# Keeping the transposed V tiles in SBUF instead of a DRAM round trip, with the attention buffers laid out again and the start of the score loop rescheduled

A Trainium2 kernel in raw Bass, reviewed for correctness before it was run.

## The reference

~~~python
import jax, jax.numpy as jnp
from jax import lax
import numpy as np
D_MODEL = 1024
BATCH = 1
SEQ = 1024
DEPTH = 2
N_ATTN_HEADS = 8
HEAD_DIM = 64
ATTN_WIDTH = N_ATTN_HEADS * HEAD_DIM
CONV_CHANNELS = D_MODEL - ATTN_WIDTH
MIX_WIDTH = ATTN_WIDTH + CONV_CHANNELS
IN_PROJ_WIDTH = 3 * ATTN_WIDTH + 2 * CONV_CHANNELS
CONV_WIDTH = 31
DILATED_PATTERNS = ((128, 1), (512, 4), (2048, 16))
MAX_DILATION = 16
BLOCK = 128
ROPE_THETA = 10000.0
D_FF = 2816
FFN_CONV_WIDTH = 3
EPS = 1e-6
NEG_INF = -1e30
POS_OFFSET_MAX = 4096
kernel_name = "hybrid_dilated_attn_conformer_convffn"
def _rmsnorm(x, gain):
    xf = x.astype(jnp.float32)
    y = xf * lax.rsqrt(jnp.mean(xf * xf, axis=-1, keepdims=True) + EPS)
    return (y * gain.astype(jnp.float32)).astype(x.dtype)
def _layernorm(x, gain, bias):
    xf = x.astype(jnp.float32)
    mu = jnp.mean(xf, axis=-1, keepdims=True)
    var = jnp.mean(jnp.square(xf - mu), axis=-1, keepdims=True)
    y = (xf - mu) * lax.rsqrt(var + EPS)
    return (y * gain.astype(jnp.float32) + bias.astype(jnp.float32)).astype(x.dtype)
def _rope_tables(positions):
    inv_freq = ROPE_THETA ** (-jnp.arange(0, HEAD_DIM, 2, dtype=jnp.float32) / HEAD_DIM)
    ang = positions.astype(jnp.float32)[..., None] * inv_freq
    return jnp.cos(ang)[:, :, None, :], jnp.sin(ang)[:, :, None, :]
def _rope(t, cos, sin):
    x1, x2 = jnp.split(t.astype(jnp.float32), 2, axis=-1)
    return jnp.concatenate([x1 * cos - x2 * sin, x2 * cos + x1 * sin], axis=-1).astype(t.dtype)
def _causal_dwconv(u, kernel, bias):
    width, c = kernel.shape
    y = lax.conv_general_dilated(
        u, kernel[:, None, :].astype(u.dtype), window_strides=(1,),
        padding=[(width - 1, 0)], dimension_numbers=('NWC', 'WIO', 'NWC'),
        feature_group_count=c)
    return y + bias.astype(u.dtype)
def _dilated_branch(q, k, v, window, dilation):
    b, s, h, dh = q.shape
    span = window // dilation
    n_prev = -(-span // BLOCK)
    nb = s // (dilation * BLOCK)
    def split(t):
        return t.reshape(b, nb, BLOCK, dilation, h, dh)
    qb, kb, vb = split(q), split(k), split(v)
    def with_history(t):
        pad = ((0, 0), (n_prev, 0), (0, 0), (0, 0), (0, 0), (0, 0))
        tp = jnp.pad(t, pad)
        parts = [tp[:, n_prev - j: n_prev - j + nb] for j in range(n_prev, 0, -1)]
        return jnp.concatenate(parts + [t], axis=2)
    kk, vv = with_history(kb), with_history(vb)
    scores = jnp.einsum('bnqrhd,bnkrhd->bnrhqk', qb, kk,
                        preferred_element_type=jnp.float32) * (dh ** -0.5)
    n_keys = (n_prev + 1) * BLOCK
    qi = jnp.arange(BLOCK)[:, None]
    kj = jnp.arange(n_keys)[None, :]
    dist = qi + n_prev * BLOCK - kj
    band = (dist >= 0) & (dist <= span)
    blk = jnp.arange(nb)[:, None, None]
    valid = band[None] & (blk * BLOCK + kj[None] - n_prev * BLOCK >= 0)
    scores = jnp.where(valid[None, :, None, None], scores, NEG_INF)
    lse = jax.nn.logsumexp(scores, axis=-1)
    p = jnp.exp(scores - lse[..., None])
    o = jnp.einsum('bnrhqk,bnkrhd->bnqrhd', p.astype(v.dtype), vv)
    o = o.reshape(b, s, h, dh)
    lse = jnp.transpose(lse, (0, 1, 4, 2, 3)).reshape(b, s, h)
    return o, lse
def _dilated_attention(q, k, v):
    b, s, h, dh = q.shape
    unit = BLOCK * MAX_DILATION
    s_pad = -(-s // unit) * unit
    pad = ((0, 0), (0, s_pad - s), (0, 0), (0, 0))
    qp, kp, vp = jnp.pad(q, pad), jnp.pad(k, pad), jnp.pad(v, pad)
    outs, lses = [], []
    for window, dilation in DILATED_PATTERNS:
        o_i, lse_i = _dilated_branch(qp, kp, vp, window, dilation)
        outs.append(o_i)
        lses.append(lse_i)
    w = jax.nn.softmax(jnp.stack(lses, axis=0), axis=0)
    o = jnp.einsum('gbsh,gbshd->bshd', w, jnp.stack(outs, axis=0).astype(jnp.float32))
    return o[:, :s].astype(q.dtype)
def setup_inputs(seed: int = 0) -> dict:
    key = jax.random.key(seed)
    ks = jax.random.split(key, 18)
    f32 = jnp.float32
    nrm = lambda k, shape, scale: jax.random.normal(k, shape, f32) * scale
    x = jax.random.normal(ks[0], (BATCH, SEQ, D_MODEL), f32)
    offsets = jax.random.randint(ks[1], (BATCH, 1), 0, POS_OFFSET_MAX, dtype=jnp.int32)
    positions = (offsets + jnp.arange(SEQ, dtype=jnp.int32)[None, :]).astype(jnp.int32)
    return {
        "x": x,
        "positions": positions,
        "mix_norm_gain": 1.0 + nrm(ks[2], (DEPTH, D_MODEL), 0.02),
        "w_in": nrm(ks[3], (DEPTH, D_MODEL, IN_PROJ_WIDTH), D_MODEL ** -0.5),
        "q_norm_gain": 1.0 + nrm(ks[4], (DEPTH, HEAD_DIM), 0.02),
        "k_norm_gain": 1.0 + nrm(ks[5], (DEPTH, HEAD_DIM), 0.02),
        "conv_dw_kernel": nrm(ks[6], (DEPTH, CONV_WIDTH, CONV_CHANNELS), CONV_WIDTH ** -0.5),
        "conv_dw_bias": nrm(ks[7], (DEPTH, CONV_CHANNELS), 0.02),
        "conv_ln_gain": 1.0 + nrm(ks[8], (DEPTH, CONV_CHANNELS), 0.02),
        "conv_ln_bias": nrm(ks[9], (DEPTH, CONV_CHANNELS), 0.02),
        "w_out": nrm(ks[10], (DEPTH, MIX_WIDTH, D_MODEL), MIX_WIDTH ** -0.5),
        "ffn_norm_gain": 1.0 + nrm(ks[11], (DEPTH, D_MODEL), 0.02),
        "w_up": nrm(ks[12], (DEPTH, D_MODEL, 2 * D_FF), D_MODEL ** -0.5),
        "ffn_dw_kernel": nrm(ks[13], (DEPTH, FFN_CONV_WIDTH, 2 * D_FF), FFN_CONV_WIDTH ** -0.5),
        "ffn_dw_bias": nrm(ks[14], (DEPTH, 2 * D_FF), 0.02),
        "w_down": nrm(ks[15], (DEPTH, D_FF, D_MODEL), D_FF ** -0.5),
    }
def reference(x, positions, mix_norm_gain, w_in, q_norm_gain, k_norm_gain,
              conv_dw_kernel, conv_dw_bias, conv_ln_gain, conv_ln_bias, w_out,
              ffn_norm_gain, w_up, ffn_dw_kernel, ffn_dw_bias, w_down):
    b, s, _ = x.shape
    cos, sin = _rope_tables(positions)
    for layer in range(DEPTH):
        h = _rmsnorm(x, mix_norm_gain[layer])
        proj = h @ w_in[layer].astype(h.dtype)
        q, k, v, conv_in = jnp.split(
            proj, [ATTN_WIDTH, 2 * ATTN_WIDTH, 3 * ATTN_WIDTH], axis=-1)
        q = q.reshape(b, s, N_ATTN_HEADS, HEAD_DIM)
        k = k.reshape(b, s, N_ATTN_HEADS, HEAD_DIM)
        v = v.reshape(b, s, N_ATTN_HEADS, HEAD_DIM)
        q = _rope(_rmsnorm(q, q_norm_gain[layer]), cos, sin)
        k = _rope(_rmsnorm(k, k_norm_gain[layer]), cos, sin)
        attn = _dilated_attention(q, k, v).reshape(b, s, ATTN_WIDTH)
        a, g = jnp.split(conv_in, 2, axis=-1)
        u = a * jax.nn.sigmoid(g)
        u = _causal_dwconv(u, conv_dw_kernel[layer], conv_dw_bias[layer])
        u = jax.nn.silu(_layernorm(u, conv_ln_gain[layer], conv_ln_bias[layer]))
        mix = jnp.concatenate([attn, u], axis=-1)
        x = x + mix @ w_out[layer].astype(mix.dtype)
        h = _rmsnorm(x, ffn_norm_gain[layer])
        up = h @ w_up[layer].astype(h.dtype)
        up = _causal_dwconv(up, ffn_dw_kernel[layer], ffn_dw_bias[layer])
        gate, val = jnp.split(up, 2, axis=-1)
        x = x + (jax.nn.silu(gate) * val) @ w_down[layer].astype(h.dtype)
    return x
_drawn_inputs = setup_inputs
def setup_inputs(seed=0):
    import zlib
    import numpy as np
    out = dict(_drawn_inputs(seed))
    spreads = {}
    factors = {'mix_norm_gain': 3.887,
     'q_norm_gain': 8.0,
     'k_norm_gain': 8.0,
     'conv_ln_gain': 4.141,
     'conv_ln_bias': 4.359,
     'ffn_norm_gain': 2.908,
     'ffn_dw_bias': 2.895}
    for name, (base, spread) in spreads.items():
        noise = np.random.default_rng([zlib.crc32(name.encode()), seed]).standard_normal(out[name].shape)
        drawn = base * np.exp(spread * noise) if base else spread * noise
        out[name] = __import__('jax').numpy.asarray(drawn.astype(out[name].dtype))
    for name, factor in factors.items():
        out[name] = (out[name] * factor).astype(out[name].dtype)
    return out
~~~

## The kernel before

This version passed the check below.

Parts that the change does not touch are left out, as marked.

~~~python
from contextlib import ExitStack
import numpy as np
import concourse.bass as bass
import concourse.mybir as mybir
F32 = mybir.dt.float32
F32R = mybir.dt.float32r
I32 = mybir.dt.int32
ALU = mybir.AluOpType
ACT = mybir.ActivationFunctionType
AX = mybir.AxisListType
P = 128
D_MODEL = 1024
SEQ = 1024
DEPTH = 2
HEADS = 8
HEAD_DIM = 64
ATTN = HEADS * HEAD_DIM
CONV_CH = D_MODEL - ATTN
TAPS = 31
PATTERNS = ((128, 1), (512, 4), (2048, 16))
ROPE_THETA = 10000.0
D_FF = 2816
FFN_TAPS = 3
EPS = 1e-6
NEG = -1e30
SCALE = HEAD_DIM ** -0.5
KT = D_MODEL // P
TB = SEQ // P
BANK = 512
CT = CONV_CH // P
PAIRS = HEADS // 2
HALF = HEAD_DIM // 2
HPT = P // HALF
QKG = 2 * HEADS // HPT
FT = D_FF // P
GROUPS = FT // 2
U_CONV, U_QK, U_V = 0, 2, 2 * CT + 2 * QKG
U_OUT = U_V + PAIRS
U_FFN = U_OUT + KT
UNITS = U_FFN + 3 * FT
M_PROJ, M_SCORE = 0, U_OUT
M_OUT = M_SCORE + HEADS * TB
M_UP = M_OUT + 2 * KT
MM = M_UP + 2 * FT
STAT_B = 2 + QKG + 2
SMALL = 2 + QKG + 1
B_QK, B_MEAN, B_LN, B_NORM2 = 1, 1 + QKG, 2 + QKG, 3 + QKG
S_QK, S_LN, S_NORM2 = 1, 1 + QKG, 2 + QKG
SQ_ADDS = KT // 2 - 1
QK_STORES = 16 * 4 * HPT * QKG
STEPS = HEADS * TB
O_AT = 22
BLOCKS = (0, 7, 1, 6, 2, 5, 3, 4)
DOWN = GROUPS * KT
X_UPD = 2 * KT + DOWN
C_PAR = TAPS + 3
F_PAR = FFN_TAPS + 1
assert CT == QKG
TAPS_OWN, TAPS_NEXT, TAPS_LATE, TAPS_ATTN = range(1, 9), range(9, 18), range(18, 20), range(20, TAPS)
TAPS_AT = (1, 0, 1, 0, 1, 1, 1, 1)
assert HEADS * sum(TAPS_AT) >= CT * len(TAPS_ATTN)
def turn_schedule():
    fills = []
    for n in range(STEPS + 9):
        if 2 <= n < STEPS + 2:
            qb = BLOCKS[(n - 2) % TB]
            for a in range(0, qb + 1, 4):
                fills.append((n, "p", n - 2, a, min(a + 4, qb + 1)))
        for half in range(2):
            first = n - O_AT - 2 * half
            if first >= 0 and first % (2 * TB) == 0:
                fills.append((n, "o", first // (2 * TB), half, None))
    return fills
FILLS = turn_schedule()
PT = len(FILLS)
assert PT % 2 == 0
LAST_FILL = [max(i for i, f in enumerate(FILLS) if f[1] == "p" and f[2] == n) for n in range(STEPS)]
# ... lines 78 to 85 left out
def trunk(nc, xT, positions, weights, gains, qk_gains, conv_par, ffn_par, inv_freq, mask, outT):
    ctx = ExitStack()
    with ctx:
        def sb(name, shape, dt=F32, to=ctx):
            return to.enter_context(nc.sbuf_tensor(name, shape, dt))
        def sem(name):
            return ctx.enter_context(nc.semaphore(name))
# ... lines 93 to 111 left out
        row_sum = small[:, 0:2 * TB].rearrange("p (h b) -> p h b", h=2)
        row_rec = small[:, 2 * TB:3 * TB]
        neg_max = small[:, 3 * TB:3 * TB + 4]
        freq = small[:, 3 * TB + 4:3 * TB + 5]
        eps_ms = sb("eps_ms", [P, TB])
        q_first, k_hh_first, k_ll_first = (sb(n, [P, SEQ], F32R) for n in ("q_first", "k_hh_first", "k_ll_first"))
        mixer = ExitStack()
        y = sb("y", [P, CT, SEQ], to=mixer)
        u_pad = sb("u_pad", [P, CT, TAPS - 1 + SEQ], to=mixer)
        squares1 = [y[:, c, :] for c in range(CT)] + [u_pad[:, c, 0:SEQ] for c in range(CT)]
        proj = ExitStack()
        m2 = sb("m2", [P, SEQ], to=proj); m4 = sb("m4", [P, SEQ], to=proj)
        o1 = sb("o1", [P, SEQ], to=proj); o2 = sb("o2", [P, SEQ], to=proj)
        tg = sb("tg", [P, SEQ], to=proj); ta = sb("ta", [P, SEQ], to=proj)
        sa = sb("sa", [P, SEQ], to=proj); sb_ = sb("sb_", [P, SEQ], to=proj)
        v_raw = (o1, ta, tg, ta)
        y_sum = u_pad[:, 0, 0:SEQ]
# ... lines 129 to 131 left out
        rope_pattern = m2[:, SEQ - HPT * P:SEQ]
        proj.close()
        attn = ExitStack()
        q_st = [q_first[:], x_hi[:, PAIRS, :]]
        k_hh = [k_hh_first[:], x_hi[:, PAIRS + 1, :]]
        k_ll = [k_ll_first[:], x_hi[:, PAIRS + 2, :]]
        stored = [sb(f"stored{i}", [P, SEQ], to=attn) for i in range(3)]
        sc = [sb(f"sc{i}", [P, SEQ], to=attn) for i in range(3)]
        pT = [sb(f"pT{i}", [P, TB, P], to=attn) for i in range(2)]
        vp = [x_lo[:, PAIRS + i, :].bitcast(F32).rearrange("p (b c) -> p b c", b=TB) for i in range(2)]
        attn.close()
        mixer.close()
        ug = sb("ug", [P, FFN_TAPS - 1 + SEQ]); uv = sb("uv", [P, FFN_TAPS - 1 + SEQ])
        cg = sb("cg", [P, SEQ]); cv = sb("cv", [P, SEQ])
        sq = [sb(f"sq{i}", [P, SEQ])[:] for i in range(2)]
        squares2 = [cg[:], cv[:], sq[0], sq[1], ug[:, 2:], uv[:, 2:], cv[:], sq[0]]
        assert GROUPS % 2
        h_odd = [sb(f"h_{part}_odd", [P, 2, SEQ], F32R) for part in ("hi", "lo")]
        h_even = [sb(f"h_{part}_even", [P, 2, SEQ], F32R) for part in ("hi", "lo")]
        h_hi, h_lo = zip(h_even, h_odd)
        w_hi.append(sb("w_hi2", [P, 1024], F32R))
        w_lo.append(sb("w_lo2", [P, 1024], F32R))
        mm = [ctx.enter_context(nc.psum_tensor(f"mm{i}", [P, 2 * BANK], F32)) for i in range(2)]
        aux = [ctx.enter_context(nc.psum_tensor(f"aux{i}", [P, 2 * BANK], F32)) for i in range(2)]
        stat_b, stat_s = aux
        o_nat = rinv[:].rearrange("p (b c) -> p b c", b=TB)
        qk_scratch = nc.dram_tensor("qk_scratch", (2 * HEADS, 2, 2, HALF, SEQ), F32, kind="Internal").ap()
        v_scratch = nc.dram_tensor("v_scratch", (PAIRS, P, TB, P), F32, kind="Internal").ap()
        const_loaded = sem("const_loaded")
        positions_loaded = sem("positions_loaded")
        params_loaded = sem("params_loaded")
        x_loaded = [sem(f"x_loaded{t}") for t in range(KT)]
        raw_loaded = [sem(f"raw_loaded{i}") for i in range(2)]
        w_hi_ready = sem("w_hi_ready")
# ... lines 166 to 170 left out
        mm_read = sem("mm_read")
        statb_full = sem("statb_full"); statb_read = sem("statb_read")
        small_full = sem("small_full"); small_read = sem("small_read")
        pow_done = sem("pow_done")
# ... lines 175 to 181 left out
        qk_copied = sem("qk_copied"); qk_sqsum = sem("qk_sqsum")
        qk_roped = sem("qk_roped")
        y_summed = sem("y_summed")
        qk_hi = sem("qk_hi"); qk_lo = sem("qk_lo")
        qk_stored = sem("qk_stored")
        v_ready = sem("v_ready"); v_turn_full = sem("v_turn_full"); v_turned = sem("v_turned")
        v_stored = [sem(f"v_stored{t}") for t in range(PAIRS)]
        ln_centered = sem("ln_centered"); ln_sq = sem("ln_sq"); ln_added = sem("ln_added")
        ln_scaled = sem("ln_scaled"); ln_act = sem("ln_act"); ln_hi = sem("ln_hi"); mix_conv = sem("mix_conv")
        head_loaded = [sem(f"head_loaded{i}") for i in range(2)]
        v_loaded = [sem(f"v_loaded{i}") for i in range(2)]
        exp_done = sem("exp_done")
        pt_full = sem("pt_full")
        pt_read = [sem(f"pt_read{i}") for i in range(2)]
        step_done = sem("step_done")
        o_read = sem("o_read")
        o_hi = sem("o_hi"); o_split = sem("o_split")
# ... lines 199 to 203 left out
        N_PARAMS = 4
# ... lines 205 to 211 left out
        def raw_count(l, base, step=0, i=0):
            return (l * (UNITS // 2) + i * (step // 2) + (base // 2 + 1)) * 16
        def plain(eng):
            eng.sem_inc(waits_passed, 1)
        block = ctx.enter_context(nc.Block())
        @block.sync
        def _(sp):
# ... lines 219 to 230 left out
            for l in range(DEPTH):
# ... lines 232 to 237 left out
                def store_qk(g):
                    for part, tiles, done in ((0, (m2, m4), qk_hi), (1, (o1, o2), qk_lo)):
                        for n, o in enumerate(tiles):
                            sp.wait_ge(done, at(l, 2 * QKG, 1 + n, 2, g))
                            for h in range(HPT):
                                sp.dma_start(qk_scratch[g * HPT + h, part, n],
                                             o[h * HALF:(h + 1) * HALF, :]).then_inc(qk_stored, 16)
                def load_head(b, h):
                    def rows(which, *part):
                        src = qk_scratch[(which * HEADS + h,) + part]
                        return src.rearrange("n d s -> (n d) s" if part else "a n d s -> (a n d) s")
                    sp.dma_start(q_st[b].bitcast(F32), rows(0)).then_inc(head_loaded[b], 16)
                    for half in (slice(0, HEAD_DIM), slice(HEAD_DIM, P)):
                        sp.dma_start(k_hh[b][half, :].bitcast(F32), rows(1, 0)).then_inc(head_loaded[b], 16)
                        sp.dma_start(k_ll[b][half, :].bitcast(F32), rows(1, 1)).then_inc(head_loaded[b], 16)
                def load_v(b, pair):
                    sp.dma_start(vp[b], v_scratch[pair]).then_inc(v_loaded[b], 16)
                if l:
                    load_pair(0)
                with sp.Fori(0, 3) as n:
                    load_pair(2, 2, n)
                with sp.Fori(0, QKG - 1) as i:
                    load_pair(8, 4, i)
                    store_qk(i)
                    load_pair(10, 4, i)
                load_pair(20)
                sp.wait_ge(qk_stored, at(l, QK_STORES, 16 + QK_STORES // QKG * (QKG - 1)))
                load_head(0, 0)
                def store_v(t):
                    sp.wait_ge(v_turned, at(l, PAIRS, t + 1))
                    sp.dma_start(v_scratch[t], (sb_ if t % 2 else sa)[:].rearrange("p (b c) -> p b c", b=TB)
                                 ).then_inc(v_stored[t], 16)
                store_v(0)
                store_qk(QKG - 1)
                store_v(1)
                load(0, 22)
                sp.wait_ge(mm_full, at(l, MM, U_OUT))
                sp.wait_ge(v_stored[0], at(l, 16, 16))
                load_v(0, 0)
                store_v(2)
                store_v(3)
                load_head(1, 1)
                sp.wait_ge(v_stored[1], at(l, 16, 16))
                load_v(1, 1)
                for t in range(2, PAIRS):
                    sp.wait_ge(v_stored[t], at(l, 16, 16))
                plain(sp)
                load(1, 23)
                for h in range(2, HEADS):
                    sp.wait_ge(mm_full, at(l, MM, M_SCORE + (h - 1) * TB))
                    load_head(h % 2, h)
                    if h % 2 == 0 and h >= PAIRS:
                        pair = h // 2
                        sp.wait_ge(step_done, at(l, STEPS, (pair - 1) * 2 * TB))
                        load_v(pair % 2, pair)
                with sp.Fori(0, (UNITS - 24) // 2) as n:
                    load_pair(24, 2, n)
            for t in range(KT):
                sp.wait_ge(x_updated, DEPTH * X_UPD + t + 1)
                sp.dma_start(outT[t * P:(t + 1) * P, :], x[:, t, :]).then_inc(out_stored, 16)
            sp.wait_ge(out_stored, 16 * KT)
        @block.tensor
        def _(pe):
            pe.wait_ge(consts_ready, 3)
            plain(pe)
            def split_product(acc, w, operand, start, stop):
                wh, wl = w
# ... lines 305 to 311 left out
            for l in range(DEPTH):
# ... lines 313 to 331 left out
                def spread(wide, s0, b0, step=0, i=0):
                    pe.wait_ge(widened, at(l, SMALL, s0 + 1, step, i))
                    pe.wait_ge(statb_read, at(l, STAT_B, b0 + 1, step, i))
                    for b in range(TB):
                        last = pe.transpose(stat_b[:, b * P:(b + 1) * P], wide[:, b * P:(b + 1) * P], ident[:])
# ... lines 337 to 359 left out
                def rope_tables():
                    pe.wait_ge(rope_sin, 2)
                    pe.wait_ge(statb_read, 2)
                    pe.wait_ge(small_read, 2)
                    for acc, src in ((stat_b, rope_s), (stat_s, rope_c)):
# ... lines 365 to 387 left out
                spread(sb_, QKG, QKG)
                def turn_v(t):
                    pe.wait_ge(v_ready, at(l, PAIRS, t + 1))
                    if t == 0:
                        pe.wait_ge(small_read, at(l, SMALL, S_LN + 1))
                    else:
                        pe.wait_ge(v_turned, at(l, PAIRS, t))
                    src = v_raw[t]
                    for b in range(TB):
                        last = pe.transpose(stat_s[:, b * P:(b + 1) * P], src[:, b * P:(b + 1) * P], ident[:])
                    last.then_inc(v_turn_full, 1)
                turn_v(0)
                unit(0, 0, U_V + 2, U_V + 2)
                turn_v(1)
                unit(1, 1, U_V + 3, U_V + 3)
                turn_v(2)
                turn_v(3)
                pe.wait_ge(statb_read, at(l, STAT_B, B_MEAN + 1))
                pe.wait_ge(v_turned, at(l, PAIRS, PAIRS))
                plain(pe)
                def scores(n):
                    h, qb = n // TB, BLOCKS[n % TB]
                    b = h % 2
                    if n % TB == 0:
                        pe.wait_ge(head_loaded[b], at(l, 80 * HEADS // 2, 80 * (h // 2 + 1)))
                    pe.wait_ge(mm_read, at(l, MM, M_SCORE + n + 1))
                    keys = (qb // 2 + 1) * 2 * P
# ... lines 415 to 419 left out
                    last.then_inc(mm_full, 1)
                def turn(f):
                    n, kind, which, a, z = FILLS[f]
                    bank = stat_b[:, f % 2 * BANK:(f % 2 + 1) * BANK]
                    pe.wait_ge(pt_read[f % 2], at(l, PT // 2, f // 2 + 1))
                    if kind == "p":
                        if which < 2 and a == 0:
                            pe.wait_ge(v_stored[2 + which], at(l, 16, 16))
                        pe.wait_ge(exp_done, at(l, STEPS, which + 1))
                        blocks = [sc[which % 3][:, kb * P:(kb + 1) * P] for kb in range(a, z)]
                    else:
                        pe.wait_ge(o_read, at(l, HEADS, 2 * which + 4))
                        blocks = [o_nat[:, qb, :] for qb in range(a * 4, a * 4 + 4)]
                    for c, block_ in enumerate(blocks):
                        last = pe.transpose(bank[:, c * P:(c + 1) * P], block_, ident[:])
                    last.then_inc(pt_full, 1)
                def attend(n):
                    h, qb = n // TB, BLOCKS[n % TB]
                    b, hh = h // 2 % 2, h % 2
                    if n % (2 * TB) == 0:
                        pe.wait_ge(v_loaded[b], at(l, 16 * PAIRS // 2, 16 * (h // 4 + 1)))
                    if n % TB == 0:
                        pe.wait_ge(o_read, at(l, HEADS, h + 1))
                    for bank in range(2):
                        fills = [f for f in range(LAST_FILL[n] + 1) if f % 2 == bank]
                        pe.wait_ge(pt_read[bank], at(l, PT // 2, len(fills) + 1))
                    out = stat_s[:, hh * BANK + qb * HEAD_DIM:hh * BANK + (qb + 1) * HEAD_DIM]
                    for kb in range(qb + 1):
                        last = pe.matmul(out, pT[n % 2][:, kb, :], vp[b][:, kb, hh * HEAD_DIM:(hh + 1) * HEAD_DIM],
                                         start=kb == 0, stop=kb == qb)
                    last.then_inc(step_done, 1)
                for n in range(STEPS + 9):
                    if n < STEPS:
                        scores(n)
                    for f in range(PT):
                        if FILLS[f][0] == n and FILLS[f][1] == "p":
                            turn(f)
                    if 3 <= n < STEPS + 3:
                        attend(n - 3)
                    for f in range(PT):
                        if FILLS[f][0] == n and FILLS[f][1] == "o":
                            turn(f)
                def out_unit(u, k0, midway=None):
                    pe.wait_ge(weights_split, at(l, UNITS, U_OUT + u + 3))
                    for b in range(2):
                        if midway and b:
                            midway()
                        pe.wait_ge(mm_read, at(l, MM, M_OUT + 2 * u + b + 1))
# ... lines 468 to 480 left out
                last.then_inc(statb_full, 1)
                pe.wait_ge(o_split, at(l, 2 * PAIRS, 2 * PAIRS))
                out_unit(0, 0)
                def ln_sums():
                    pe.wait_ge(ln_added, at(l, CT - 1, CT - 1))
                    pe.wait_ge(o_read, at(l, HEADS, HEADS + 2))
                    sums((tg[:],), ones[:, 0:1], 1, S_LN)
                out_unit(1, 0, midway=ln_sums)
# ... lines 489 to 530 left out
                up(0, 3)
                pe.wait_ge(statb_read, at(l, STAT_B, B_NORM2 + 2))
                pe.wait_ge(small_read, at(l, SMALL, S_NORM2 + 2))
                plain(pe)
# ... lines 535 to 541 left out
        def _(act):
# ... lines 543 to 549 left out
            for l in range(DEPTH):
                def hi(slot, base, step=0, i=0):
                    raw = base % 2
                    act.wait_ge(raw_loaded[raw], raw_count(l, base, step, i))
                    act.activation(w_hi[slot][:], w_raw[raw][:], ACT.Copy).then_inc(w_hi_ready, 1)
                def unit_done(mbase, mstep=0, i=0):
                    act.wait_ge(mm_full, at(l, MM, mbase + 1, mstep, i))
# ... lines 557 to 562 left out
                def widen(wide, n, s0, step=0, i=0):
                    act.wait_ge(pow_done, at(l, SMALL, s0 + 1, step, i))
                    act.activation(wide[:].rearrange("p (g w) -> p g w", g=TB * n),
                                   small[:, 0:TB * n].unsqueeze(2).broadcast_to([P, TB * n, P // n]),
                                   ACT.Copy).then_inc(widened, 1)
                def split_x(norm, t, updates):
                    act.wait_ge(x_updated, at(l, X_UPD, updates + t + 1))
# ... lines 570 to 584 left out
                def read_rinv(b0):
                    act.wait_ge(statb_full, at(l, STAT_B, b0 + 1))
                    act.activation(rinv[:], stat_b[:], ACT.Copy).then_inc(statb_read, 1)
                def conv_gate(c):
                    act.wait_ge(gate_pre, at(l, CT, 1, 1, c))
# ... lines 590 to 594 left out
                def qk_read(half, mbase, i=0):
                    unit_done(mbase + half, 4, i)
                    act.activation((ta, tg)[half][:], mm[half][:], ACT.Copy)
                    act.activation((sa, sb_)[half][:], mm[half][:], ACT.Square).then_inc(qk_copied, 1)
                    hi(half, mbase + half + 2, 4, i)
                def qk_norm(i):
                    small_mean(TB * HPT, S_QK, HEAD_DIM, 1, i, eps=0.0)
                    widen(sb_, HPT, S_QK, 1, i)
                def qk_split(i):
                    for n, (m, o) in enumerate(((m2, o1), (m4, o2))):
                        act.wait_ge(qk_roped, at(l, 2 * QKG, 1 + n, 2, i))
                        act.activation(m[:].bitcast(F32R), o[:], ACT.Copy).then_inc(qk_hi, 1)
                small_mean(TB, 0, D_MODEL)
                unit_done(0)
# ... lines 609 to 622 left out
                with act.Fori(0, QKG - 1) as i:
                    unit_done(4, 4, i)
                    hi(0, 6, 4, i)
                    qk_norm(i)
                    unit_done(5, 4, i)
                    hi(1, 7, 4, i)
                    conv_gate(i + 1)
                    conv_first_tap(i + 1)
                    qk_split(i)
                    qk_read(0, 6, i)
                    qk_read(1, 6, i)
                def read_turned_v(t):
                    act.wait_ge(v_turn_full, at(l, PAIRS, t + 1))
                    if t >= 2:
                        act.wait_ge(v_stored[t - 2], at(l, 16, 16))
                    act.activation((sb_ if t % 2 else sa)[:], stat_s[:], ACT.Copy).then_inc(v_turned, 1)
                unit_done(U_V)
                hi(0, U_V + 2)
                qk_norm(QKG - 1)
                unit_done(U_V + 1)
                hi(1, U_V + 3)
                read_turned_v(0)
                qk_split(QKG - 1)
                unit_done(U_V + 2)
                hi(0, U_V + 4)
                read_turned_v(1)
                unit_done(U_V + 3)
                hi(1, U_V + 5)
                read_turned_v(2)
                read_turned_v(3)
                def exps(n):
                    h, qb = n // TB, BLOCKS[n % TB]
                    s = sc[n % 3][:, 0:(qb + 1) * P]
                    act.wait_ge(mm_read, at(l, MM, M_SCORE + n + 3))
                    if n % TB == 0:
                        act.wait_ge(o_read, at(l, HEADS, h + 1))
                    act.activation(s, s, ACT.Exp, bias=neg_max[:, n % 4:n % 4 + 1], scale=-1.0,
                                   accum_out=row_sum[:, h % 2, qb:qb + 1]).then_inc(exp_done, 1)
                def read_turn(f):
                    n, kind, which, a, z = FILLS[f]
                    act.wait_ge(pt_full, at(l, PT, f + 1))
                    bank = stat_b[:, f % 2 * BANK:(f % 2 + 1) * BANK]
                    if kind == "p":
                        if which >= 2:
                            act.wait_ge(step_done, at(l, STEPS, which - 1))
                        act.activation(pT[which % 2][:, a:z, :], bank[:, 0:(z - a) * P].rearrange(
                            "p (k q) -> p k q", q=P), ACT.Copy).then_inc(pt_read[f % 2], 1)
                    else:
                        act.activation(x_hi[:, which, a * BANK:(a + 1) * BANK], bank, ACT.Copy).then_inc(o_hi, 1)
                        act.activation(o_nat[:, a * 4:(a + 1) * 4, :], bank.rearrange("p (b c) -> p b c", c=P),
                                       ACT.Copy).then_inc(pt_read[f % 2], 1)
                for n in range(STEPS + 9):
                    for f in range(PT):
                        if FILLS[f][0] == n and FILLS[f][1] == "p":
                            read_turn(f)
                    if n < STEPS:
                        exps(n)
                    for f in range(PT):
                        if FILLS[f][0] == n and FILLS[f][1] == "o":
                            read_turn(f)
                def out_done(u):
                    unit_done(M_OUT + 2 * u + 1)
                    hi(u % 2, U_OUT + u + 2)
                for c in range(CT):
                    act.wait_ge(ln_centered, at(l, CT, c + 1))
                    if c >= 2:
                        act.wait_ge(ln_added, at(l, CT - 1, max(1, c - 2)))
                    act.activation((sa, sb_)[c % 2][:], y[:, c, :], ACT.Square).then_inc(ln_sq, 1)
                out_done(0)
                small_mean(TB, S_LN, CONV_CH)
                widen(sb_, 1, S_LN)
                out_done(1)
                read_rinv(B_LN)
                for c in range(CT):
                    act.wait_ge(ln_scaled, at(l, CT, c + 1))
                    act.activation(y[:, c, :], y[:, c, :], ACT.Silu, bias=cpar[:, l * CT + c, TAPS + 2:TAPS + 3],
                                   scale=cpar[:, l * CT + c, TAPS + 1:TAPS + 2]).then_inc(ln_act, 1)
                out_done(2)
                for c in range(CT):
                    act.wait_ge(ln_act, at(l, CT, c + 1))
                    act.activation(x_hi[:, PAIRS + c, :], y[:, c, :], ACT.Copy).then_inc(ln_hi, 1)
                out_done(3)
                out_done(4)
# ... lines 706 to 725 left out
                def up(g, n, j=0, ahead=True):
# ... lines 727 to 740 left out
                    else:
                        act.wait_ge(hidden_f32, at(l, FT, t + 1, 4, j))
                        act.activation(h_hi[g % 2][:, n // 2, :], cv[:], ACT.Copy).then_inc(hidden_hi, 1)
                for n in range(4):
                    up(0, n, ahead=n < 3)
# ... lines 746 to 754 left out
        def _(dve):
# ... lines 756 to 796 left out
            for l in range(DEPTH):
                def lo(slot, base, step=0, i=0):
                    dve.wait_ge(w_hi_ready, at(l, UNITS, base + 1, step, i))
                    dve.tensor_tensor(w_lo[slot][:], w_raw[base % 2][:], w_hi[slot][:].bitcast(F32),
# ... lines 801 to 836 left out
                else:
# ... lines 838 to 846 left out
                    add_square(KT - 1, squares1, 0)
                def taps(c, which):
                    for j in which:
                        dve.scalar_tensor_tensor(y[:, c, :], u_pad[:, c, j:j + SEQ], cpar[:, l * CT + c, j:j + 1],
# ... lines 851 to 855 left out
                def conv_gate(c, mbase, i=0):
                    dve.wait_ge(qk_stored, at(l, QK_STORES, 16, QK_STORES // QKG, i))
                    scaled(o2[:], 1, mbase, 4, i)
                    dve.drain().then_inc(gate_pre, 1)
# ... lines 860 to 873 left out
                def qk_norm(i):
                    dve.wait_ge(statb_full, at(l, STAT_B, 2, 1, i))
                    dve.scalar_tensor_tensor(ta[:], ta[:], qkg[:, l * QKG + i, 0:1], stat_b[:], ALU.mult, ALU.mult)
                    dve.scalar_tensor_tensor(tg[:], tg[:], qkg[:, l * QKG + i, 1:2], stat_b[:], ALU.mult,
                                             ALU.mult).then_inc(statb_read, 1)
                    dve.drain()
                def qk_rope(i, read_v=None):
                    dve.wait_ge(qk_stored, at(l, QK_STORES, 16, QK_STORES // QKG, i))
                    dve.tensor_tensor(o1[:], ta[:], cos[:], ALU.mult)
                    dve.tensor_tensor(m2[:], tg[:], sin[:], ALU.mult)
# ... lines 884 to 891 left out
                def qk_split(i):
                    for n, (m, o) in enumerate(((m2, o1), (m4, o2))):
                        dve.wait_ge(qk_hi, at(l, 2 * QKG, 1 + n, 2, i))
                        dve.tensor_tensor(o[:].bitcast(F32R), o[:], m[:], ALU.subtract).then_inc(qk_lo, 1)
                dve.wait_ge(statb_read, at(l, STAT_B, 2))
                dve.memset(u_pad[:, :, 0:TAPS - 1], 0.0)
                dve.wait_ge(params_loaded, 16 * N_PARAMS)
# ... lines 899 to 906 left out
                if l == 0:
                    dve.wait_ge(rope_full, 1)
                    dve.tensor_copy(sin[:], stat_b[:]).then_inc(rope_ready, 1)
                    dve.tensor_copy(cos[:], stat_s[:]).then_inc(rope_ready, 1)
                dve.wait_ge(rope_ready, 2)
                plain(dve)
# ... lines 913 to 927 left out
                taps(CT - 1, TAPS_NEXT[:4])
                dve.wait_ge(qk_stored, at(l, QK_STORES, 16 + QK_STORES // QKG * (QKG - 1)))
                v_read(0)
                lo(0, U_V + 2)
                taps(CT - 1, TAPS_NEXT[4:])
                qk_norm(QKG - 1)
                lo(1, U_V + 3)
                dve.wait_ge(v_turn_full, at(l, PAIRS, 1))
                qk_rope(QKG - 1, read_v=lambda: v_read(1))
                qk_split(QKG - 1)
                v_read(2)
                lo(0, U_V + 4)
                for c in range(CT // 2):
                    taps(c, TAPS_LATE)
                dve.wait_ge(v_turn_full, at(l, PAIRS, 2))
                v_read(3)
                lo(1, U_V + 5)
                for c in range(CT // 2, CT):
                    taps(c, TAPS_LATE)
                def add_mask(n):
                    keys = (BLOCKS[n % TB] + 1) * P
                    dve.wait_ge(mm_full, at(l, MM, M_SCORE + n + 1))
                    if n == 0:
                        dve.wait_ge(qk_stored, at(l, QK_STORES, QK_STORES + 16))
                    if n >= 3:
                        dve.wait_ge(pt_full, at(l, PT, LAST_FILL[n - 3] + 1))
                    plain(dve)
                    dve.tensor_tensor_reduce(sc[n % 3][:, 0:keys], mm[n % 2][:, 0:keys],
                                             logcount[:, SEQ - keys:SEQ], -SCALE, 3e38, ALU.add, ALU.min,
                                             neg_max[:, n % 4:n % 4 + 1]).then_inc(mm_read, 1)
                def read_turn(f):
                    n, kind, which, a, z = FILLS[f]
                    if kind == "p":
                        return
                    fills = [g for g in range(f + 1) if g % 2 == f % 2]
                    dve.wait_ge(pt_read[f % 2], at(l, PT // 2, len(fills) + 1))
                    out = (slice(None), which, slice(a * BANK, (a + 1) * BANK))
                    dve.tensor_tensor(x_lo[out], rinv[:, a * BANK:(a + 1) * BANK], x_hi[out].bitcast(F32),
                                      ALU.subtract)
                    dve.drain().then_inc(o_split, 1)
                def read_out(h):
                    hh = h % 2
                    dve.wait_ge(step_done, at(l, STEPS, (h + 1) * TB))
                    dve.reciprocal(row_rec, row_sum[:, hh, :])
                    dve.drain()
                    dve.tensor_tensor(o_nat[:, :, hh * HEAD_DIM:(hh + 1) * HEAD_DIM],
                                      stat_s[:, hh * BANK:(hh + 1) * BANK].rearrange("p (b c) -> p b c", b=TB),
                                      row_rec.unsqueeze(2).broadcast_to([P, TB, HEAD_DIM]),
                                      ALU.mult).then_inc(o_read, 1)
                attn_taps = [(c, j) for c in range(CT) for j in TAPS_ATTN]
                for n in range(STEPS + 9):
                    if n < STEPS:
                        add_mask(n)
                        for c, j in [attn_taps.pop(0) for _ in range(min(TAPS_AT[n % TB], len(attn_taps)))]:
                            ch = c
                            dve.scalar_tensor_tensor(y[:, ch, :], u_pad[:, ch, j:j + SEQ],
                                                     cpar[:, l * CT + ch, j:j + 1], y[:, ch, :], ALU.mult, ALU.add)
                            done = dve.drain()
                            if j == TAPS_ATTN[-1]:
                                done.then_inc(conv_y, 1)
                    for f in range(PT):
                        if FILLS[f][0] == n:
                            read_turn(f)
                    if n >= 11 and (n - 11) % TB == 0:
                        read_out((n - 11) // TB)
                def out_add(u):
                    for b in range(2):
                        add_to_x(u % 4 * 2 + b, mm[b], mm_full, mm_read, M_OUT + 2 * u + b, MM)
                dve.wait_ge(statb_full, at(l, STAT_B, B_MEAN + 1))
                for c in range(CT):
                    dve.scalar_tensor_tensor(y[:, c, :], stat_b[:], -1.0 / CONV_CH, y[:, c, :], ALU.mult,
                                             ALU.add).then_inc(ln_centered, 1)
                dve.drain().then_inc(statb_read, 1)
                for u in range(2):
                    out_add(u)
                    lo(u % 2, U_OUT + 2 + u)
                dve.wait_ge(statb_read, at(l, STAT_B, B_LN + 2))
                for c in range(CT):
                    dve.tensor_tensor(y[:, c, :], y[:, c, :], rinv[:], ALU.mult).then_inc(ln_scaled, 1)
# ... lines 1007 to 1030 left out
                dve.drain()
                dve.wait_ge(statb_read, at(l, STAT_B, B_NORM2 + 2))
                def up(g, n, j=0, ahead=True, between=()):
                    f, q, t = up_unit(g, n), 4 * g + n, 2 * g + n // 2
# ... lines 1035 to 1080 left out
        def _(pool):
# ... lines 1082 to 1095 left out
            for l in range(DEPTH):
# ... lines 1097 to 1108 left out
                with pool.Fori(0, QKG) as i:
                    pool.wait_ge(qk_copied, at(l, 2 * QKG, 2, 2, i))
                    pool.tensor_tensor(sa[:], sa[:], sb_[:], ALU.add).then_inc(qk_sqsum, 1)
                    pool.wait_ge(small_read, at(l, SMALL, S_QK + 2, 1, i))
                    by_head = small[:].rearrange("p (b h) -> p b h", h=HPT)
# ... lines 1114 to 1151 left out
def kernel(x, positions, mix_norm_gain, w_in, q_norm_gain, k_norm_gain, conv_dw_kernel, conv_dw_bias, conv_ln_gain,
# ... lines 1153 to 1182 left out
    ins = {
        "xT": a["x"][0].T, "positions": a["positions"].reshape(SEQ), "weights": weights, "gains": gains,
        "qk_gains": qk, "conv_par": conv_par, "ffn_par": ffn_par, "inv_freq": np.tile(freq, HPT)[:, None],
# ... lines 1186 to 1189 left out
    aps = {k: nc.dram_tensor(k, v.shape, mybir.dt.from_np(v.dtype), kind="ExternalInput").ap() for k, v in ins.items()}
    out = nc.dram_tensor("outT", (D_MODEL, SEQ), F32, kind="ExternalOutput").ap()
# ... lines 1192 to 1195 left out
~~~

## The change

The transposed V of all four head pairs now stays in SBUF (`v_home` is `sa`, `sb_`, a new `v_third`, and `v_fourth` in the attention scope), so `v_scratch`, its stores and loads and their semaphores disappear. The score and probability tiles are placed again over the dead projection tiles, so that the first two score rows need not wait for the last Q/K store. The last V transpose, one weight split and four convolution taps move into the attention loop, so that scoring starts earlier.

~~~diff
--- before.py
+++ after.py
@@ -57,9 +57,9 @@
 F_PAR = FFN_TAPS + 1
 assert CT == QKG
 TAPS_OWN, TAPS_NEXT, TAPS_LATE, TAPS_ATTN = range(1, 9), range(9, 18), range(18, 20), range(20, TAPS)
 TAPS_AT = (1, 0, 1, 0, 1, 1, 1, 1)
-assert HEADS * sum(TAPS_AT) >= CT * len(TAPS_ATTN)
+assert HEADS * sum(TAPS_AT) >= CT * len(TAPS_ATTN) + CT // 2 * len(TAPS_LATE)
 def turn_schedule():
     fills = []
     for n in range(STEPS + 9):
         if 2 <= n < STEPS + 2:
@@ -114,8 +114,9 @@
         neg_max = small[:, 3 * TB:3 * TB + 4]
         freq = small[:, 3 * TB + 4:3 * TB + 5]
         eps_ms = sb("eps_ms", [P, TB])
         q_first, k_hh_first, k_ll_first = (sb(n, [P, SEQ], F32R) for n in ("q_first", "k_hh_first", "k_ll_first"))
+        v_third = sb("v_third", [P, SEQ])
         mixer = ExitStack()
         y = sb("y", [P, CT, SEQ], to=mixer)
         u_pad = sb("u_pad", [P, CT, TAPS - 1 + SEQ], to=mixer)
         squares1 = [y[:, c, :] for c in range(CT)] + [u_pad[:, c, 0:SEQ] for c in range(CT)]
@@ -134,12 +135,14 @@
         attn = ExitStack()
         q_st = [q_first[:], x_hi[:, PAIRS, :]]
         k_hh = [k_hh_first[:], x_hi[:, PAIRS + 1, :]]
         k_ll = [k_ll_first[:], x_hi[:, PAIRS + 2, :]]
-        stored = [sb(f"stored{i}", [P, SEQ], to=attn) for i in range(3)]
-        sc = [sb(f"sc{i}", [P, SEQ], to=attn) for i in range(3)]
+        v_fourth = sb("v_fourth", [P, SEQ], to=attn)
         pT = [sb(f"pT{i}", [P, TB, P], to=attn) for i in range(2)]
-        vp = [x_lo[:, PAIRS + i, :].bitcast(F32).rearrange("p (b c) -> p b c", b=TB) for i in range(2)]
+        sc = [sb(f"sc{i}", [P, SEQ], to=attn) for i in (2, 0, 1)]
+        sc = sc[1:] + sc[:1]
+        v_home = [sa[:], sb_[:], v_third[:], v_fourth[:]]
+        vp = [v.rearrange("p (b c) -> p b c", b=TB) for v in v_home]
         attn.close()
         mixer.close()
         ug = sb("ug", [P, FFN_TAPS - 1 + SEQ]); uv = sb("uv", [P, FFN_TAPS - 1 + SEQ])
         cg = sb("cg", [P, SEQ]); cv = sb("cv", [P, SEQ])
@@ -155,9 +158,8 @@
         aux = [ctx.enter_context(nc.psum_tensor(f"aux{i}", [P, 2 * BANK], F32)) for i in range(2)]
         stat_b, stat_s = aux
         o_nat = rinv[:].rearrange("p (b c) -> p b c", b=TB)
         qk_scratch = nc.dram_tensor("qk_scratch", (2 * HEADS, 2, 2, HALF, SEQ), F32, kind="Internal").ap()
-        v_scratch = nc.dram_tensor("v_scratch", (PAIRS, P, TB, P), F32, kind="Internal").ap()
         const_loaded = sem("const_loaded")
         positions_loaded = sem("positions_loaded")
         params_loaded = sem("params_loaded")
         x_loaded = [sem(f"x_loaded{t}") for t in range(KT)]
@@ -184,13 +186,11 @@
         y_summed = sem("y_summed")
         qk_hi = sem("qk_hi"); qk_lo = sem("qk_lo")
         qk_stored = sem("qk_stored")
         v_ready = sem("v_ready"); v_turn_full = sem("v_turn_full"); v_turned = sem("v_turned")
-        v_stored = [sem(f"v_stored{t}") for t in range(PAIRS)]
         ln_centered = sem("ln_centered"); ln_sq = sem("ln_sq"); ln_added = sem("ln_added")
         ln_scaled = sem("ln_scaled"); ln_act = sem("ln_act"); ln_hi = sem("ln_hi"); mix_conv = sem("mix_conv")
         head_loaded = [sem(f"head_loaded{i}") for i in range(2)]
-        v_loaded = [sem(f"v_loaded{i}") for i in range(2)]
         exp_done = sem("exp_done")
         pt_full = sem("pt_full")
         pt_read = [sem(f"pt_read{i}") for i in range(2)]
         step_done = sem("step_done")
@@ -249,10 +249,8 @@
                     sp.dma_start(q_st[b].bitcast(F32), rows(0)).then_inc(head_loaded[b], 16)
                     for half in (slice(0, HEAD_DIM), slice(HEAD_DIM, P)):
                         sp.dma_start(k_hh[b][half, :].bitcast(F32), rows(1, 0)).then_inc(head_loaded[b], 16)
                         sp.dma_start(k_ll[b][half, :].bitcast(F32), rows(1, 1)).then_inc(head_loaded[b], 16)
-                def load_v(b, pair):
-                    sp.dma_start(vp[b], v_scratch[pair]).then_inc(v_loaded[b], 16)
                 if l:
                     load_pair(0)
                 with sp.Fori(0, 3) as n:
                     load_pair(2, 2, n)
@@ -262,35 +260,17 @@
                     load_pair(10, 4, i)
                 load_pair(20)
                 sp.wait_ge(qk_stored, at(l, QK_STORES, 16 + QK_STORES // QKG * (QKG - 1)))
                 load_head(0, 0)
-                def store_v(t):
-                    sp.wait_ge(v_turned, at(l, PAIRS, t + 1))
-                    sp.dma_start(v_scratch[t], (sb_ if t % 2 else sa)[:].rearrange("p (b c) -> p b c", b=TB)
-                                 ).then_inc(v_stored[t], 16)
-                store_v(0)
                 store_qk(QKG - 1)
-                store_v(1)
                 load(0, 22)
                 sp.wait_ge(mm_full, at(l, MM, U_OUT))
-                sp.wait_ge(v_stored[0], at(l, 16, 16))
-                load_v(0, 0)
-                store_v(2)
-                store_v(3)
                 load_head(1, 1)
-                sp.wait_ge(v_stored[1], at(l, 16, 16))
-                load_v(1, 1)
-                for t in range(2, PAIRS):
-                    sp.wait_ge(v_stored[t], at(l, 16, 16))
                 plain(sp)
                 load(1, 23)
                 for h in range(2, HEADS):
                     sp.wait_ge(mm_full, at(l, MM, M_SCORE + (h - 1) * TB))
                     load_head(h % 2, h)
-                    if h % 2 == 0 and h >= PAIRS:
-                        pair = h // 2
-                        sp.wait_ge(step_done, at(l, STEPS, (pair - 1) * 2 * TB))
-                        load_v(pair % 2, pair)
                 with sp.Fori(0, (UNITS - 24) // 2) as n:
                     load_pair(24, 2, n)
             for t in range(KT):
                 sp.wait_ge(x_updated, DEPTH * X_UPD + t + 1)
@@ -400,12 +380,8 @@
                 unit(0, 0, U_V + 2, U_V + 2)
                 turn_v(1)
                 unit(1, 1, U_V + 3, U_V + 3)
                 turn_v(2)
-                turn_v(3)
-                pe.wait_ge(statb_read, at(l, STAT_B, B_MEAN + 1))
-                pe.wait_ge(v_turned, at(l, PAIRS, PAIRS))
-                plain(pe)
                 def scores(n):
                     h, qb = n // TB, BLOCKS[n % TB]
                     b = h % 2
                     if n % TB == 0:
@@ -422,10 +398,10 @@
                     n, kind, which, a, z = FILLS[f]
                     bank = stat_b[:, f % 2 * BANK:(f % 2 + 1) * BANK]
                     pe.wait_ge(pt_read[f % 2], at(l, PT // 2, f // 2 + 1))
                     if kind == "p":
-                        if which < 2 and a == 0:
-                            pe.wait_ge(v_stored[2 + which], at(l, 16, 16))
+                        if which == 0:
+                            pe.wait_ge(statb_read, at(l, STAT_B, B_MEAN + 1))
                         pe.wait_ge(exp_done, at(l, STEPS, which + 1))
                         blocks = [sc[which % 3][:, kb * P:(kb + 1) * P] for kb in range(a, z)]
                     else:
                         pe.wait_ge(o_read, at(l, HEADS, 2 * which + 4))
@@ -434,11 +410,11 @@
                         last = pe.transpose(bank[:, c * P:(c + 1) * P], block_, ident[:])
                     last.then_inc(pt_full, 1)
                 def attend(n):
                     h, qb = n // TB, BLOCKS[n % TB]
-                    b, hh = h // 2 % 2, h % 2
-                    if n % (2 * TB) == 0:
-                        pe.wait_ge(v_loaded[b], at(l, 16 * PAIRS // 2, 16 * (h // 4 + 1)))
+                    b, hh = h // 2, h % 2
+                    if n == 0:
+                        pe.wait_ge(v_turned, at(l, PAIRS, PAIRS))
                     if n % TB == 0:
                         pe.wait_ge(o_read, at(l, HEADS, h + 1))
                     for bank in range(2):
                         fills = [f for f in range(LAST_FILL[n] + 1) if f % 2 == bank]
@@ -450,8 +426,11 @@
                     last.then_inc(step_done, 1)
                 for n in range(STEPS + 9):
                     if n < STEPS:
                         scores(n)
+                    if n == 0:
+                        turn_v(3)
+                        plain(pe)
                     for f in range(PT):
                         if FILLS[f][0] == n and FILLS[f][1] == "p":
                             turn(f)
                     if 3 <= n < STEPS + 3:
@@ -632,11 +611,9 @@
                     qk_read(0, 6, i)
                     qk_read(1, 6, i)
                 def read_turned_v(t):
                     act.wait_ge(v_turn_full, at(l, PAIRS, t + 1))
-                    if t >= 2:
-                        act.wait_ge(v_stored[t - 2], at(l, 16, 16))
-                    act.activation((sb_ if t % 2 else sa)[:], stat_s[:], ACT.Copy).then_inc(v_turned, 1)
+                    act.activation(v_home[t], stat_s[:], ACT.Copy).then_inc(v_turned, 1)
                 unit_done(U_V)
                 hi(0, U_V + 2)
                 qk_norm(QKG - 1)
                 unit_done(U_V + 1)
@@ -646,11 +623,9 @@
                 unit_done(U_V + 2)
                 hi(0, U_V + 4)
                 read_turned_v(1)
                 unit_done(U_V + 3)
-                hi(1, U_V + 5)
                 read_turned_v(2)
-                read_turned_v(3)
                 def exps(n):
                     h, qb = n // TB, BLOCKS[n % TB]
                     s = sc[n % 3][:, 0:(qb + 1) * P]
                     act.wait_ge(mm_read, at(l, MM, M_SCORE + n + 3))
@@ -662,8 +637,10 @@
                     n, kind, which, a, z = FILLS[f]
                     act.wait_ge(pt_full, at(l, PT, f + 1))
                     bank = stat_b[:, f % 2 * BANK:(f % 2 + 1) * BANK]
                     if kind == "p":
+                        if which == 0:
+                            act.wait_ge(qk_stored, at(l, QK_STORES, QK_STORES + 16))
                         if which >= 2:
                             act.wait_ge(step_done, at(l, STEPS, which - 1))
                         act.activation(pT[which % 2][:, a:z, :], bank[:, 0:(z - a) * P].rearrange(
                             "p (k q) -> p k q", q=P), ACT.Copy).then_inc(pt_read[f % 2], 1)
@@ -676,8 +653,12 @@
                         if FILLS[f][0] == n and FILLS[f][1] == "p":
                             read_turn(f)
                     if n < STEPS:
                         exps(n)
+                    if n == 0:
+                        read_turned_v(3)
+                    if n == 2:
+                        hi(1, U_V + 5)
                     for f in range(PT):
                         if FILLS[f][0] == n and FILLS[f][1] == "o":
                             read_turn(f)
                 def out_done(u):
@@ -940,15 +921,12 @@
                 for c in range(CT // 2):
                     taps(c, TAPS_LATE)
                 dve.wait_ge(v_turn_full, at(l, PAIRS, 2))
                 v_read(3)
-                lo(1, U_V + 5)
-                for c in range(CT // 2, CT):
-                    taps(c, TAPS_LATE)
                 def add_mask(n):
                     keys = (BLOCKS[n % TB] + 1) * P
                     dve.wait_ge(mm_full, at(l, MM, M_SCORE + n + 1))
-                    if n == 0:
+                    if n == 2:
                         dve.wait_ge(qk_stored, at(l, QK_STORES, QK_STORES + 16))
                     if n >= 3:
                         dve.wait_ge(pt_full, at(l, PT, LAST_FILL[n - 3] + 1))
                     plain(dve)
@@ -973,12 +951,14 @@
                     dve.tensor_tensor(o_nat[:, :, hh * HEAD_DIM:(hh + 1) * HEAD_DIM],
                                       stat_s[:, hh * BANK:(hh + 1) * BANK].rearrange("p (b c) -> p b c", b=TB),
                                       row_rec.unsqueeze(2).broadcast_to([P, TB, HEAD_DIM]),
                                       ALU.mult).then_inc(o_read, 1)
-                attn_taps = [(c, j) for c in range(CT) for j in TAPS_ATTN]
+                attn_taps = [(c, j) for c in range(CT) for j in (TAPS_ATTN if c < CT // 2 else range(18, TAPS))]
                 for n in range(STEPS + 9):
                     if n < STEPS:
                         add_mask(n)
+                        if n == 3:
+                            lo(1, U_V + 5)
                         for c, j in [attn_taps.pop(0) for _ in range(min(TAPS_AT[n % TB], len(attn_taps)))]:
                             ch = c
                             dve.scalar_tensor_tensor(y[:, ch, :], u_pad[:, ch, j:j + SEQ],
                                                      cpar[:, l * CT + ch, j:j + 1], y[:, ch, :], ALU.mult, ALU.add)
~~~

## The check

The check is the build for the chip, then a run in the instruction-level simulator with its race detector on. The run must end, and the outputs must be finite and agree with the reference within bounds. The ways it can end:

A. it passes
B. a data race: two accesses to the same memory (SBUF, PSUM or DRAM) that nothing orders, a PSUM bank conflict among them
C. a semaphore race: a wait that different increments can meet, or an increment or clear that is not ordered with a wait and can change what the wait sees
D. deadlock or hang: instructions wait on each other for ever, whether the build finds the cycle, the simulator stops, or the run times out
E. NaN or inf turns up in an output or on the way
F. wrong values: finite, but they differ from the reference by more than the check allows
G. a read of memory that was never written or still holds another tile's data, or an access out of bounds
H. the build refuses the kernel: no space, an operand or instruction that the hardware rules do not allow, or a check of the builder such as low-precision accumulation
I. the chip stops the program with an error

## The review, before the run

**Layout.** `proj` allocates m2, m4, o1, o2, tg, ta, sa, sb_ in order, and `attn` starts again at the same address. The old `stored0..2` covered m2, m4 and o1, and the old `sc0` covered o2. The new map is:
- `v_fourth` = m2
- pT0 = m4, pT1 = o1
- sc[2] = o2, sc[0] = tg, sc[1] = ta (after the list rotation)
- sa and sb_ stay live as V

**m2, m4, o1, o2 against `store_qk(QKG - 1)`.** These four tiles are sources of the last group's 16 DMAs, and those DMAs increment only `qk_stored`. The full count is `QK_STORES + 16` = 1040 in layer 0; the wait for the first three groups is 784.
- sc[2] on o2: DVE waits at `n == 2` before its first write. Safe.
- pT0 and pT1: ACT waits `qk_stored` under `if which == 0` in `read_turn`, at n = 2. Safe.
- `v_fourth` on m2: ACT writes it in `read_turned_v(3)`, placed after `exps(0)` at n = 0. Its only direct wait is `act.wait_ge(v_turn_full, at(l, PAIRS, t + 1))`. This comes two steps before ACT's own `qk_stored` wait.

**Can the m2 write be ordered indirectly?**
- `exps(0)` waits for `add_mask(0)`, which no longer waits for `qk_stored`; that wait moved to n = 2.
- `turn_v(3)` waits for `v_ready` 4 and `v_turned` 3. `v_read(2)` and `v_read(3)` write tg and ta, which are not stored tiles. Part of `v_read` is not shown, but it has no need of the full store count.
- `scores(0)` waits for `head_loaded[0]`, but SP issues `load_head(0, 0)` before `store_qk(QKG - 1)`.
- ACT's weight waits up to then concern units up to 20, also loaded before that store.

No visible path leads from completion of the m2 reads to ACT's overwrite. The old code wrote nothing to m2 during attention, and its DVE waited for the full store at n = 0. This is an unordered DMA read against an ACT write. It deserves the least trust. In time the store probably finishes long before, so values may be right, but a race detector goes by ordering.

**ta and tg.** `turn_v(2)` reads tg before `scores(0)`; `add_mask(0)` waits for that score. `turn_v(3)` reads ta before `scores(1)`; `add_mask(1)` waits for score 1, and PE completes in order. Safe.

**sa, sb_, v_third.** V is read until the last `attend`. The LN squares into sa and sb_ follow `ln_centered`, which follows PE sums issued after the loop. `v_third` has no other user. Safe.

**PSUM.** `turn_v(3)` waits `v_turned` 3 before refilling `stat_s`, and `attend(0)` waits `v_turned` 4. The first `turn` waits `statb_read` at `B_MEAN + 1` before overwriting `stat_b`. Safe.

**Progress.** ACT runs hi(1, 21) after `exps(2)`; DVE runs its lo after `add_mask(3)`. SP's `load(1, 23)` waits for that split, with nothing circular: score 3 and `exps(2)` do not need it. Heads 4 to 7 need group 3 in `qk_scratch`; their loads wait on scores that follow DVE's n = 2 wait. Safe.

**Taps.** 2·11 + 2·13 = 48 taps; 8·6 = 48 slots, so the list empties and `conv_y` still gets four increments. Each channel keeps its tap order.

**Layout and numerics.** V has the same [position, block, channel] form as through DRAM, still fp32. No uninitialised V is read, since all four turns precede `attend(0)`.

**Space.** `v_third` adds 4 KiB per partition for the whole kernel. A rough sum of the tiles gives about 220 KiB against 224 KiB active. The old kernel was already near 216 KiB, so this probably fits, but part of the list is hidden.

Chances: A 12%, B 76%, C 2%, D 2%, E 0.5%, F 1%, G 1%, H 5%, I 0.5%.

Forecast: B.

## The result

The version failed with a data race.

~~~text
RaceCondition: Single-core race (core 0)
WRITE(v_fourth) without proper synchronization with prior op READ(m2) that updates qk_stored to 800, but this WRITE only waited on qk_stored >= 784. The prior op is SDMA packets on HWDGE queue of SP (qSPDynamicHW) engines 0,1,2,3,4,5,6,7,8,9,10,11,12,13,14,15 (#89 on engine 0).
Prior Instruction I-245 :  SP DMACopy wait:S[qk_hi]>=7 out=[dt.float32@qk_scratch_set+1572864:[[1024, 32], [1, 1024]]] in=[dt.float32@m2_set:[[1024, 32], [1, 1024]]] queue=qSPDynamicHW mode=Copy oob_is_err=True cce_op=AluOpType.bypass single_packet=False ant_dge_precooked=True  update:S[qk_stored]+=16
Current Instruction I-7757 : ACT Activation wait:S[v_turn_full]>=4 out=[dt.float32@v_fourth_set:[[1024, 128], [1, 1024]]] in=[dt.float32@aux1_set:[[1024, 128], [1, 1024]], 0, 1, 0] func=ActivationFunctionType.Copy  update:S[v_turned]++1
~~~

## The repair

A later version passed the same check. Against the failing version:

~~~diff
--- before.py
+++ after.py
@@ -606,18 +606,20 @@
                     unit_done(5, 4, i)
                     hi(1, 7, 4, i)
                     conv_gate(i + 1)
                     conv_first_tap(i + 1)
                     qk_split(i)
                     qk_read(0, 6, i)
                     qk_read(1, 6, i)
                 def read_turned_v(t):
                     act.wait_ge(v_turn_full, at(l, PAIRS, t + 1))
+                    if t == 3:
+                        act.wait_ge(qk_stored, at(l, QK_STORES, QK_STORES + 16))
                     act.activation(v_home[t], stat_s[:], ACT.Copy).then_inc(v_turned, 1)
                 unit_done(U_V)
                 hi(0, U_V + 2)
                 qk_norm(QKG - 1)
                 unit_done(U_V + 1)
                 hi(1, U_V + 3)
                 read_turned_v(0)
                 qk_split(QKG - 1)
                 unit_done(U_V + 2)
~~~

## Why

**The lines.** The new layout puts `v_fourth` first in the `attn` scope, which starts at the address where the closed `proj` scope began. `v_fourth` therefore lies on `m2`. ACT fills it with `act.activation(v_home[t], stat_s[:], ACT.Copy).then_inc(v_turned, 1)` at t = 3. The only wait in that function is `act.wait_ge(v_turn_full, at(l, PAIRS, t + 1))`, and ACT calls it at n = 0, after `exps(0)`.

**The message.** `HPT` is 4 and `QKG` is 4, so each `store_qk` call issues 16 DMAs (2 parts, 2 tiles, 4 heads). These add 256 to `qk_stored`. The waits start at 16, so in layer 0 the value is 16 + 3·256 = 784 after three groups and 1040 after four. The first DMA of group 3 reads `m2` and takes the count to 800.

The other numbers agree. `S[qk_hi]>=7` is 1 + 2·3, group 3 and tile `m2`. The output offset 1572864 is 12·131072, which is scratch row g·HPT + h = 12, so h = 0. `S[v_turn_full]>=4` is the turn t = 3 of layer 0.

ACT was therefore ordered only after the 784 that earlier work had already waited for. Nothing made it wait for the last group's DMAs to finish reading `m2`.

**How the order was lost.** Before the change, `add_mask` waited for `QK_STORES + 16` at n = 0. `exps(0)` waits for `mm_read` from `add_mask(0)`, so ACT's work after `exps(0)` came after the whole store. The change moved that wait to n = 2, which suits the new place of `sc[2]` on `o2`. It also put a new ACT write to `m2` at n = 0. ACT's own wait, under `if which == 0` in `read_turn`, comes at n = 2 and protects only the `pT` tiles on `m4` and `o1`.

**The repair.** It adds `if t == 3:` and `act.wait_ge(qk_stored, at(l, QK_STORES, QK_STORES + 16))` in front of the copy. In layer 0 that is a wait for 1040.

- It waits for the completion of all 16 DMAs of the last group, the four that read `m2` among them, so it orders the real conflict. It does not merely quiet the check.
- Waiting for the full count rather than 848 (after the fourth `m2` store) is the right choice, because DMAs in flight on one semaphore need not complete in order.
- It adds no cycle. SP issues those stores on `qk_hi` and `qk_lo`, which ACT's and DVE's `qk_split(QKG - 1)` produce before the attention loop.
- It adds nothing for t = 0 to 2, whose destinations are `sa`, `sb_` and `v_third`, not sources of the stores.

The later wait in `read_turn` stays and is now redundant on ACT. DVE's wait at n = 2 is still needed, since no printed line makes `add_mask(2)` wait for ACT's t = 3 copy.

The tap list, the move of the weight split and the new PE waits have nothing to do with this fault. Dropping `v_scratch` bears on it in that the fourth V tile then needed a home, and `v_fourth` lies on `m2`. The repaired version passes with all of them unchanged.

**Alternative.** Putting the DVE wait back at n = 0 should also order the write, through `mm_read` and `exps(0)`, at the cost of delaying the first score rows (not run).

**Not settled.** The run stopped at the first race, so it does not show whether any value would have come out wrong.

## On a chip

The hazard is real on a chip: the Trainium skill's page "DMA: Bandwidth & Descriptors" says that only the full completion count of a DMA's semaphore tells that its data has landed, and nothing else here holds ACT back. If a store were late, transposed V would go into the high part of K for heads 4 to 7 (scratch rows 12 to 15) and the attention would be silently wrong. How likely that is depends on timing that no run shows.

## The review in hindsight

The review was right in both letter and place. The deciding step was to overlay the two scopes by allocation order ("`v_fourth` = m2") and then to ask, for each tile that the last `store_qk` reads, which wait covers its first new writer. Three of the four had one. For the fourth it wrote that "Its only direct wait is `act.wait_ge(v_turn_full, at(l, PAIRS, t + 1))`" and that this comes "two steps before ACT's own `qk_stored` wait".

It then looked for an indirect order, through `exps(0)`, `turn_v(3)`, `scores(0)` and the weight loads, before concluding that none led to the full count. Its figure of 784 matches the run: the message shows a wait on 784 against a DMA that brings the count to 800, short of the 1040 that the review gave as the full count.

It also noticed that the old wait at n = 0 had moved, which is the other half of the cause. Its closing of the `sc[2]` suspicion is borne out by the repaired version, which passes with DVE's wait as it was. For `pT` the repaired run cannot tell, since the new ACT wait covers those tiles too, but the wait under `if which == 0` does stand before the first `pT` write. No flaw shows that bears on the outcome; the space estimate was rough, and the build accepted the kernel.

## What to carry to other kernels

When a tile is placed over memory that a DMA still reads, list every first writer of that memory and find for each what orders it after the DMA's reads, as here a wait on the DMA's full completion count, earlier in that engine's own program or through a chain of semaphores. When a wait is moved later, check every engine that inherited its order, and every write newly placed between the old position and the new one. A wait for earlier groups on the same counter does not cover the last group.
